# A change to a kernel

A Trainium2 kernel in raw Bass. Each change is traced through the code before it is run; then its result is given, and at the end why.

## The inputs

From the reference program:

~~~python
D_MODEL = 1024
BATCH = 1
SEQ = 256
DEPTH = 2
CHUNK = 64
HEAD_DIM = 64
ROPE_THETA = 10000.0
NORM_EPS = 1e-6
A_GROUPS = 4
A_WIDTH = A_GROUPS * HEAD_DIM
A_BLOCK = 128
B_Q_HEADS = 8
B_KV_HEADS = 2
B_WINDOW = 128
B_WIN_CHUNKS = B_WINDOW // CHUNK
C_HEADS = 4
C_LATENT = 128
C_IDX_HEADS = 4
C_IDX_DIM = 64
C_TOPK_MAX = 256
C_Q_BLOCK = 128
D_GROUPS = 4
D_GROUP_DIM = 64
D_WIDTH = D_GROUPS * D_GROUP_DIM
D_POOL_SIZES = (2, 4, 8, 16)
N_BRANCH = 4
FFN_HIDDEN = ((-(-8 * D_MODEL // 3) + 255) // 256) * 256
IN_SIZES = (
    2 * A_WIDTH,
    B_Q_HEADS * HEAD_DIM,
    B_KV_HEADS * HEAD_DIM,
    B_KV_HEADS * HEAD_DIM,
    C_HEADS * HEAD_DIM,
    C_LATENT,
    C_IDX_HEADS * C_IDX_DIM,
    C_IDX_DIM,
    C_IDX_HEADS,
    D_WIDTH,
    N_BRANCH * D_MODEL,
)
IN_WIDTH = int(sum(IN_SIZES))
kernel_name = 'hybrid_gated_streaming_block'
~~~

The reference program's inputs, by name, type and shape:

~~~text
x: float32 [1, 256, 1024]
positions: int32 [1, 256]
norm_mix: float32 [2, 1024]
w_in: float32 [2, 1024, 6340]
a_v_gain: float32 [2, 256]
a_w_spatial: float32 [2, 4, 128, 128]
a_b_spatial: float32 [2, 4, 128]
a_w_out: float32 [2, 256, 1024]
b_q_gain: float32 [2, 64]
b_k_gain: float32 [2, 64]
b_sinks: float32 [2, 8]
b_w_out: float32 [2, 512, 1024]
c_q_gain: float32 [2, 64]
c_k_gain: float32 [2, 64]
c_latent_gain: float32 [2, 128]
c_w_uk: float32 [2, 128, 64]
c_w_uv: float32 [2, 128, 64]
c_w_out: float32 [2, 256, 1024]
d_w_group: float32 [2, 4, 64, 64]
d_scale: float32 [2, 256]
d_w_out: float32 [2, 256, 1024]
w_o: float32 [2, 1024, 1024]
norm_ffn: float32 [2, 1024]
w_gate_up: float32 [2, 1024, 5632]
w_down: float32 [2, 2816, 1024]
~~~

## The kernel

This version passes the check below. Parts that the changes do not touch are left out, as marked.

~~~python
from contextlib import ExitStack
import numpy as np
import concourse.bass as bass
from concourse import mybir
F32 = mybir.dt.float32
F32R = mybir.dt.float32r
I32 = mybir.dt.int32
ALU = mybir.AluOpType
ACT = mybir.ActivationFunctionType
AX_X = mybir.AxisListType.X
P = 128
D_MODEL = 1024
SEQ = 256
# ... lines 14 to 22 left out
FFN = 2816
TB = SEQ // P
# ... lines 25 to 28 left out
N = 512
PIECES = 4
FC = 256
NF = FFN // FC
# ... lines 33 to 38 left out
PROJ = [("idx", C_LAT, C_ZD - C_LAT), ("kv", C_BK, N), ("bq", C_BQ, N), ("za", C_ZA, N), ("zd", C_ZD, 256)]
BRANCHES = ["A", "D", "B", "C"]
BRANCH_ID = {"A": 0, "B": 1, "C": 2, "D": 3}
OUT_K = {"A": 2, "B": 4, "C": 2, "D": 2}
PAIRS = -(-NF // 2)
def pair_of(j):
# ... lines 45 to 51 stand in the diff
        first[key] = len(units)
        units.extend(parts)
    for j, (name, _, _) in enumerate(PROJ):
        add(("proj", name), [("in", PROJ[j][1], PROJ[j][2], h) for h in range(2)])
    for b in BRANCHES:
        for c in range(2):
            col = C_ZG + BRANCH_ID[b] * D_MODEL + c * N
            add(("gate", b, c), [("in", col, N, h) for h in range(2)])
# ... lines 60 to 74 left out
UNITS, FIRST = plan_units()
NU = len(UNITS)
RING = 5
assert NU % RING == 0
SLOT = []
for kind, _, _, k in UNITS:
# ... lines 81 to 85 left out
ATTN = [("B", 0), ("B", 1), ("C", 0), ("C", 1)]
def turned_blocks(i):
    return 2 if ATTN[i][0] == "B" else ATTN[i][1] + 1
def main_uses():
    uses, pair = [], 0
    def chunk(name):
        nonlocal pair
        for tb in range(TB):
            uses.append(((*name, tb), 2 * pair + tb))
        pair = 1 - pair
    for name, _, _ in PROJ:
# ... lines 97 to 113 left out
def mixer_uses():
    def turned(stage):
        return [((stage, tb, h), (2 + h) if tb == 0 else h) for tb in range(TB) for h in range(2)]
    uses = turned("hT")
    uses += [(("latT",), 1), (("TI", 0), 2), (("TI", 1), 3), (("kv",), 0),
# ... lines 119 to 122 left out
    for i, (m, tb) in enumerate(ATTN):
        if i + 1 < len(ATTN):
            for k in range(2):
                uses.append((("S", i + 1, k), k))
        for k in range(turned_blocks(i)):
            uses.append((("T", i, k), 2 + k))
        uses.append((("Y", i), 3 if m == "B" else (0, 2)[tb]))
# ... lines 130 to 136 stand in the diff
    for name, bank in uses:
        at[name] = (bank, per[bank])
        per[bank] += 1
    return at, per
MAIN, MAIN_PER = numbered(main_uses())
MIX, MIX_PER = numbered(mixer_uses())
# ... lines 143 to 159 left out
QUARTER = 32
QUARTERS = P // QUARTER
MOVES = QUARTERS * QUARTERS
class Signal:
    def __init__(self, sem, per_layer, early=0):
        self.sem, self.per_layer, self.early = sem, per_layer, early
    def nth(self, l, n):
        return self.sem, l * self.per_layer + (n + self.early)
def trunk_kernel(nc, x, positions, norm_mix, w_in, a_v_gain, a_w_spatial, a_b_spatial, a_w_out,
# ... lines 169 to 172 left out
    with ExitStack() as ctx:
# ... lines 174 to 184 left out
        y_ac_hi = sb("y_ac_hi", [P, 2, SEQ], F32R)
        y_ac_lo = sb("y_ac_lo", [P, 2, SEQ], F32R)
        y_d_hi = sb("y_d_hi", [P, 2, SEQ], F32R)
        y_d_lo = sb("y_d_lo", [P, 2, SEQ], F32R)
        y_h_hi = sb("y_h_hi", [P, 4, SEQ], F32R)
        y_h_lo = sb("y_h_lo", [P, 4, SEQ], F32R)
        merged = sb("merged", [P, TB, D_MODEL])
# ... lines 192 to 207 left out
        logits = sb("logits", [P, 4, SEQ])
        probs = sb("probs", [P, 4, SEQ])
# ... lines 210 to 226 left out
        ident = sb("ident", [P, P])
# ... lines 228 to 247 left out
        mix = ctx.enter_context(nc.psum_tensor("mix", [P, 4, N], F32))
        early = []
        def signal(name, per_layer):
            return Signal(sem(name), per_layer)
# ... lines 252 to 268 left out
        place_free = signal("place_free", NU)
        main_full = [signal(f"main_full{b}", MAIN_PER[b]) for b in range(4)]
        main_drained = [signal_from_1(f"main_drained{b}", MAIN_PER[b]) for b in range(4)]
        mix_full = [signal(f"mix_full{b}", MIX_PER[b]) for b in range(4)]
        mix_drained = [signal_from_1(f"mix_drained{b}", MIX_PER[b]) for b in range(4)]
# ... lines 274 to 279 left out
        lat_normed = signal("lat_normed", 1)
        wt_masked = signal("wt_masked", 1)
        roped = {n: signal(f"roped_{n}", 1) for n in "IKQCJ"}
        za_squared = signal("za_squared", 2)
        gelu_arg = signal("gelu_arg", 2)
        gelu_tanh = signal("gelu_tanh", 2)
        gelu_ready = signal("gelu_ready", 2)
        v_normed = signal("v_normed", 1)
        ya_ready = signal("ya_ready", 1)
        y_hi = signal("y_hi", 2 + len(ATTN))
        indexed = signal("indexed", 2)
        merge_product = signal("merge_product", 16)
        row_max = signal("row_max", len(ATTN))
        exp_ready = signal("exp_ready", TB)
# ... lines 294 to 304 stand in the diff
        centred = sem("centred")
        averages = sem("averages")
        const_sin = sem("const_sin")
        gained_tables = {n: signal(f"gained_tables_{n}", 3) for n in "QKJ"}
        stored = sem("stored")
        alone_dve, alone_pe, alone_sp, alone_act = (sem(f"alone_{e}") for e in ("dve", "pe", "sp", "act"))
        def main_bank(*use):
            return MAIN[use][0]
        def mix_bank(*use):
            return MIX[use][0]
# ... lines 315 to 326 left out
        def mix_is_drained(l, *use):
            bank, n = MIX[use]
            return mix_drained[bank].nth(l, n + 1)
        def mix_is_free(l, *use):
            bank, n = MIX[use]
            return mix_drained[bank].nth(l, n)
# ... lines 333 to 368 left out
        def tok(tb):
            return slice(tb * P, (tb + 1) * P)
# ... lines 371 to 388 left out
                for tb in range(TB):
                    OUT_SLOT[b, c, tb] = AT["out", b] if OUT_K[b] == 2 else AT["out", b, c]
        WO = AT["wo", 0]
# ... lines 392 to 415 stand in the diff
        HEADS = {"I": (heads_a, roped_a), "K": (heads_b, roped_b), "Q": (heads_a, roped_a),
                 "C": (heads_c, roped_c)}
        gain_rows = lat_t[0:KT, 0:P]
        angle = logits[:, 0, 0:HD].rearrange("p (t k) -> p t k", t=TB)
        turns, reduced, whole = (logits[:, r, 0:2 * HD].rearrange("p (a t k) -> p a t k", a=2, t=TB) for r in (1, 2, 3))
        block = ctx.enter_context(nc.Block())
        @block.sync
        def _(sp):
            def load_positions():
                sp.dma_start(pos_i[:], positions[0].rearrange("(t p) -> p t", p=P),
                             allow_slow_non_contiguous=True).then_inc(pos_in, 16)
            def load_tokens(tb, h):
                cols = slice(h * N, (h + 1) * N)
                sp.dma_start(xs[:, tb, cols], x[0, tok(tb), cols]).then_inc(x_in[tb][h], 16)
            def load_unit(l, u):
                kind, a, b, h = UNITS[u]
                s = u % RING
                sp.wait_ge(*place_free.nth(l, u + 1)).then_inc(alone_sp, 1)
                rows = slice(h * PIECES * P, (h + 1) * PIECES * P)
# ... lines 435 to 460 left out
                elif kind == "gu":
                    for half in range(2):
                        c0 = half * FFN + a * FC
# ... lines 464 to 470 left out
            def load_gain(l):
                if l == 0:
                    sp.dma_start(gain_rows, norm_mix[0].rearrange("(k p) -> k p", p=P)).then_inc(gain_in.sem, 16)
                    return
                sp.wait_ge(*act_lo_ready.nth(l - 1, 4))
                sp.dma_start(g_mix[:], norm_mix[l].rearrange("(k p) -> p k", p=P),
                             allow_slow_non_contiguous=True).then_inc(gain_in.sem, 16)
            def load_params(l):
# ... lines 479 to 488 left out
                for dst, src in params:
                    sp.dma_start(dst, src, allow_slow_non_contiguous=True).then_inc(params_in.sem, 16)
            def load_late_params(l):
# ... lines 492 to 502 left out
                assert len(params) == N_LATE_PARAMS
                for dst, src in params:
                    sp.dma_start(dst, src, allow_slow_non_contiguous=True).then_inc(late_params_in.sem, 16)
            def load_middle(l):
                sp.wait_ge(*main_is_drained(l, "proj", "kv", 1))
                sp.dma_start(v_mid[0:CHUNK], v_b[CHUNK:P, 0]).then_inc(mid_in.sem, 16)
                sp.dma_start(v_mid[CHUNK:P], v_b[0:CHUNK, 1]).then_inc(mid_in.sem, 16)
            def move_pair(l, j, quarters):
                if quarters[0] == 0:
                    for f in pair_of(j):
                        for tb in range(TB):
                            sp.wait_ge(*mix_is_drained(l, "gu", f, tb))
                    if j > 0:
# ... lines 516 to 523 stand in the diff
            for l in range(DEPTH):
                load_unit(l, 0)
                load_unit(l, 1)
                if l > 0:
                    load_params(l)
                    load_late_params(l)
                for u in range(2, NU):
                    load_unit(l, u)
                    if (l, u) == (0, RING):
                        load_params(0)
                    if (l, u) == (0, RING + 2):
                        load_late_params(0)
                    if u == FIRST["gate", "A", 1] and l + 1 < DEPTH:
# ... lines 537 to 543 stand in the diff
            for tb in range(TB):
                for c in range(2):
                    sp.wait_ge(*main_drained[main_bank("dn", c, tb)].nth(DEPTH, 0))
                    cols = slice(c * N, (c + 1) * N)
                    sp.dma_start(out[0, tok(tb), cols], xs[:, tb, cols]).then_inc(stored, 16)
            sp.wait_ge(stored, 2 * TB * 16)
        @block.gpsimd
        def _(pool):
# ... lines 552 to 557 left out
            for s in range(RING):
                nc.gpsimd.memset(top8[:, s:s + 1], 0.0).then_inc(place_free.sem, 1)
            for k, signal_ in enumerate(early):
                nc.gpsimd.memset(junk[:, k:k + 1], 0.0).then_inc(signal_.sem, 1)
            nc.gpsimd.memset(ident[:], 0.0).then_inc(const_pool, 1)
# ... lines 563 to 584 left out
            nc.gpsimd.tensor_scalar(turns, turns, ROUNDER, None, ALU.subtract).then_inc(const_angles, 1)
# ... lines 586 to 606 left out
            assert done == ANGLE_STEPS
            def gain_tables(l, kind):
# ... lines 609 to 616 left out
                                        g_head[:, g:g + 1, :].to_broadcast([P, TB, HD]), ALU.mult
                                        ).then_inc(gained_tables[kind].sem, 1)
                for a in range(2):
# ... lines 620 to 625 stand in the diff
                for tile, width in ((pool_a, SEQ), (pool_b, P)):
                    nc.gpsimd.affine_select(out=tile[:], in_=tile[:], compare_op=ALU.is_ge, fill=0.0, base=0,
                                            pattern=[[0, len(D_POOLS)], [1, width]], channel_multiplier=-1
# ... lines 629 to 636 left out
            def centred_averages():
# ... lines 638 to 647 left out
                assert done == POOL_CONSTS
            for l in range(DEPTH):
                for name in NORMS:
                    if (l, name) == (0, "mix"):
                        bounded_averages()
                    else:
                        power(l, name)
                    for kind in {"lat": "KQ", "v": "J"}.get(name, ""):
# ... lines 656 to 661 stand in the diff
                act.wait_ge(const_angles, ANGLE_STEPS)
                nc.scalar.activation(sin_t[:, :, 1, :], reduced[:, 0], ACT.Sin).then_inc(const_sin, 1)
                nc.scalar.activation(cos_t[:, :, 0, :], reduced[:, 1], ACT.Sin).then_inc(const_sin, 1)
                act.wait_ge(const_sin, 2)
                nc.scalar.activation(sin_t[:, :, 0, :], sin_t[:, :, 1, :], ACT.Copy, scale=-1.0).then_inc(const_sin, 1)
                nc.scalar.activation(cos_t[:, :, 1, :], cos_t[:, :, 0, :], ACT.Copy).then_inc(const_sin, 1)
            def split(l, u, only=None):
                for half, a, b in halves_of(l, u):
                    if only in (None, half):
                        act.wait_ge(*unit_landed(l, u))
                        nc.scalar.activation(high(u)[:, a:b], arrived(u)[:, a:b], ACT.Copy).then_inc(hi_ready, 1)
# ... lines 673 to 675 left out
            def x_squares(l, name, tb):
# ... lines 677 to 679 left out
                else:
                    for h in range(2):
                        act.wait_ge(x_in[tb][h], 16)
                    for c in range(2):
                        act.wait_ge(*main_drained[main_bank("dn", c, tb)].nth(l, 0))
# ... lines 685 to 694 left out
            def high_gained(l, stage, tb, halves=range(2)):
                for h in halves:
                    act.wait_ge(*mix_is_drained(l, stage, tb, h))
# ... lines 698 to 705 left out
            def project_out(l, name, tb):
# ... lines 707 to 733 left out
                elif name == "bq":
                    act.wait_ge(*mix_is_full(l, "TI", 1))
                    nc.scalar.activation(heads_a[:, tb, :, :], z.rearrange("p (h d) -> p h d", d=HD),
                                         ACT.Copy, scale=r).then_inc(drained, 1)
# ... lines 738 to 741 left out
                elif name == "za":
                    nc.scalar.activation(za[:, tb, :], z, ACT.Copy, scale=r).then_inc(drained, 1)
# ... lines 744 to 746 left out
                else:
                    nc.scalar.activation(zd[:, tb, :], z[:, 0:256], ACT.Copy, scale=r).then_inc(drained, 1)
            def drain(l, dst, *use, src=None, func=ACT.Copy, scale=1.0):
                act.wait_ge(*mix_is_full(l, *use))
                nc.scalar.activation(dst, mix[:, mix_bank(*use), :] if src is None else src, func, scale=scale
                                     ).then_inc(mix_drained[mix_bank(*use)].sem, 1)
            def drain_pairs(l, name, first, banks, last_cols=N):
# ... lines 754 to 767 left out
            def exps(l, i):
                _, tb = ATTN[i]
# ... lines 770 to 772 left out
                if ATTN[i][0] == "B":
                    nc.scalar.activation(row[:, 3, :], row[:, 2, :], ACT.Exp)
                    for odd in range(2):
# ... lines 776 to 780 left out
                        e.then_inc(mix_drained[bank].sem, 1)
# ... lines 782 to 786 left out
            def y_high(l, dst, scale, *use, k=2, n=N):
                act.wait_ge(*mix_is_full(l, *use))
                src = mix[:, mix_bank(*use), 0:n]
                return nc.scalar.activation(dst, src.rearrange("p (k t) -> p k t", k=k), ACT.Copy, scale=scale)
            def steps(l, s):
# ... lines 792 to 801 left out
                if s == PE_AT["kv"]:
# ... lines 803 to 806 left out
                    act.wait_ge(*mix_is_drained(l, "kv"))
# ... lines 808 to 815 left out
                for tb in range(TB):
                    if s == PE_AT[f"idx{tb}"]:
                        if tb == 1:
                            act.wait_ge(*indexed.nth(l, 1))
                        for odd in range(2):
                            drain(l, logits[:, odd::2, 0:keys(tb)], "idx", tb, odd,
# ... lines 822 to 845 left out
                if s == PE_AT["yaT"]:
                    y_high(l, y_ac_hi[:], 0.5, "yaT").then_inc(y_hi.sem, 1)
                if s == PE_AT["ydT"]:
                    for odd in range(2):
                        part = slice(HD * odd, HD * odd + HD)
                        act.wait_ge(*mix_is_full(l, "ydT", odd))
                        for a in range(2):
                            e = nc.scalar.activation(y_d_hi[part, a, :],
                                                     mix[part, mix_bank("ydT", odd), a * SEQ:(a + 1) * SEQ],
                                                     ACT.Copy, scale=s_grp[part, a:a + 1])
                    e.then_inc(y_hi.sem, 1)
                for i, (m, tb) in enumerate(ATTN):
# ... lines 858 to 860 left out
                    if s == Y_AT[i]:
                        if i == 2:
                            act.wait_ge(*main_is_full(l, "out", "A", 1, 1))
                        k = 4 if m == "B" else 2
                        y_high(l, Y[m][0][:, 0:k, tok(tb)], 1.0, "Y", i, k=k, n=k * P).then_inc(y_hi.sem, 1)
                if s == WO:
# ... lines 867 to 882 stand in the diff
                            if f == 0 and tb == 0:
                                act.wait_ge(*scales_ready.nth(l, 2))
                            act.wait_ge(*mix_is_full(l, "gu", f, tb))
                            if f >= 2:
                                act.wait_ge(*mix_is_drained(l, "gu", f - 2, tb))
                            nc.scalar.activation(gates[:, tb, 0, FC * (f % 2):FC * (f % 2) + FC],
                                                 mix[:, mix_bank("gu", f, tb), 0:FC], ACT.Tanh,
                                                 scale=rs_half[:, 1, tb:tb + 1]).then_inc(ffn_tanh.sem, 1)
            for l in range(DEPTH):
                if l == 0:
                    act.wait_ge(warm_in, 1)
                    nc.scalar.activation(act_spare[:], rope_t[:, 0, 0:1], ACT.Copy).then_inc(alone_act, 1)
# ... lines 895 to 932 left out
        def _(dve):
# ... lines 934 to 949 left out
            def split(l, u, only=None):
                for half, a, b in halves_of(l, u):
                    if only in (None, half):
                        dve.wait_ge(*high_part(l, u, half))
                        nc.vector.tensor_tensor(low(u)[:, a:b], arrived(u)[:, a:b], high(u)[:, a:b].bitcast(F32),
                                                ALU.subtract).then_inc(lo_ready, 1)
            def gain_half(l, stage, tb, h):
# ... lines 957 to 961 left out
                nc.vector.tensor_tensor(by4(sq[:, h, :]), by4(mix[:, bank, :]),
                                        over_tokens(gain[:, 4 * h:4 * h + 4]), ALU.mult
                                        ).then_inc(mix_drained[bank].sem, 1)
# ... lines 965 to 969 left out
            def first_low(tb, h):
# ... lines 971 to 978 left out
                dve.wait_ge(*gained_low(0, "hT", tb, h)).then_inc(mix_drained[bank].sem, 1)
# ... lines 980 to 987 left out
            def averages_centred():
                dve.wait_ge(const_pool, POOL_CONSTS)
                for g, w in enumerate(D_POOLS):
                    at = pool_a[:, g, 0:w - 1]
                    nc.vector.tensor_tensor(at, at, ident[:, 0:w - 1], ALU.subtract).then_inc(centred, 1)
            def merged_low(l, tb):
                for h in range(2):
                    bank = mix_bank("mT", tb, h)
                    dve.wait_ge(*act_hi_ready.nth(l, 4 + 2 * tb + h + 1))
                    nc.vector.scalar_tensor_tensor(out=act_lo[:, 4 * h:4 * h + 4, tok(tb)], in0=by4(mix[:, bank, :]),
                                                   scalar=0.5, in1=act_hi[:, 4 * h:4 * h + 4, tok(tb)].bitcast(F32),
                                                   op0=ALU.mult, op1=ALU.subtract
                                                   ).then_inc(mix_drained[bank].sem, 1)
# ... lines 1001 to 1049 left out
            def index_scores(l, tb):
# ... lines 1051 to 1053 left out
                for odd in range(2):
                    dve.wait_ge(*mix_is_drained(l, "idx", tb, odd))
# ... lines 1056 to 1089 left out
            def gated(l):
# ... lines 1091 to 1098 left out
                ins.then_inc(mix_drained[bank].sem, 1)
            def softmax_in(l, i):
# ... lines 1101 to 1116 left out
                for odd in range(2):
                    bank = mix_bank("S", i, odd)
                    nc.vector.tensor_tensor(logits[:, odd::2, 0:keys(tb)], score_view(bank, tb),
                                            mask_c[:, mask_cols(tb)].unsqueeze(1).to_broadcast([P, 2, keys(tb)]),
                                            ALU.add).then_inc(mix_drained[bank].sem, 1)
                for odd in range(2):
                    dve.wait_ge(*mix_is_drained(l, "S", i, odd))
# ... lines 1124 to 1126 left out
            def softmax_out(l, i):
# ... lines 1128 to 1130 left out
                if m == "B":
                    for odd in range(2):
                        dve.wait_ge(*mix_is_drained(l, "S", i, odd))
# ... lines 1134 to 1147 left out
            def y_low(l, n, hi, lo, scale, *use, k=2, cols=N):
                bank = mix_bank(*use)
                dve.wait_ge(*y_hi.nth(l, n))
                nc.vector.scalar_tensor_tensor(out=lo, in0=mix[:, bank, 0:cols].rearrange("p (k t) -> p k t", k=k),
                                               scalar=scale, in1=hi.bitcast(F32), op0=ALU.mult, op1=ALU.subtract
                                               ).then_inc(mix_drained[bank].sem, 1)
# ... lines 1154 to 1168 left out
            def add_residual(l, *use):
                _, c, tb = use
# ... lines 1171 to 1174 left out
            def hidden(l, f, tb):
                bank = mix_bank("gu", f, tb)
                cols = slice(FC * (f % 2), FC * (f % 2) + FC)
                h = gates[:, tb, 1, cols]
                dve.wait_ge(*ffn_tanh.nth(l, 2 * f + tb + 1))
                step(l, nc.vector.scalar_tensor_tensor(out=h, in0=gates[:, tb, 0, cols], scalar=1.0,
                                                       in1=mix[:, bank, 0:FC], op0=ALU.add, op1=ALU.mult))
                for k in range(2):
                    part = slice(k * P, (k + 1) * P)
                    ins = nc.vector.scalar_tensor_tensor(out=hidden_at(f, k, tb), in0=by_quarters(h[:, part]),
                                                         scalar=ffn_scale[:, tb:tb + 1],
                                                         in1=by_quarters(mix[:, bank, FC + k * P:FC + (k + 1) * P]),
# ... lines 1187 to 1207 stand in the diff
                            [(c, tb) for c in range(2) for tb in range(TB)]
                    for c, tb in order:
                        if s == OUT_SLOT[b, c, tb] + 1 and b == "B":
# ... lines 1211 to 1228 left out
                if s == PE_AT["wT"] + 1:
                    dve.wait_ge(*mix_is_drained(l, "wT"))
# ... lines 1231 to 1276 left out
                if s == PE_AT["ydT"]:
                    dve.wait_ge(*y_hi.nth(l, 2))
                    for odd in range(2):
# ... lines 1280 to 1286 left out
                        ins.then_inc(mix_drained[bank].sem, 1)
                if s == PE_AT["yaT"]:
                    y_low(l, 1, y_ac_hi[:], y_ac_lo[:], 0.5, "yaT")
                for i, (m, tb) in enumerate(ATTN):
                    if s == Y_AT[i]:
                        k = 4 if m == "B" else 2
                        hi, lo = Y[m]
# ... lines 1294 to 1310 left out
                if s == WO + 5:
                    mean_of_sums(l, "ffn", D_MODEL)
                    scales(l, "ffn", 1)
# ... lines 1314 to 1330 stand in the diff
                count[0] = merges[0] = 0
                if l == 0:
                    dve.wait_ge(gain_turned, 1)
# ... lines 1334 to 1380 left out
        def _(pe):
            def segment(l, use, parts, tb, hi, lo, releases, first=True, last=True, needs=()):
# ... lines 1383 to 1387 left out
                else:
                    bank = mix_bank(*use)
                    dst, full = mix[:, bank, :], mix_full[bank].sem
                    if first:
                        pe.wait_ge(*mix_is_free(l, *use))
                seen = set()
                for n, (u, piece, k) in enumerate(parts):
# ... lines 1395 to 1405 left out
                    if n == 0 and -1 in releases:
                        ins.then_inc(place_free.sem, 1)
# ... lines 1408 to 1411 left out
                    elif n in releases:
                        ins.then_inc(place_free.sem, 1)
            def first_products(half, kind):
                bank = main_bank("proj", PROJ[0][0], 0)
                _, a, b = halves_of(0, 0)[half]
# ... lines 1417 to 1429 left out
            def turn(l, stage, tb, halves=range(2)):
                src = merged if stage == "mT" else xs
                for h in halves:
# ... lines 1433 to 1439 left out
                    else:
                        pe.wait_ge(*main_drained[main_bank("dn", h, tb)].nth(l, 0))
                    pe.wait_ge(*mix_is_free(l, stage, tb, h))
# ... lines 1443 to 1446 left out
                    ins.then_inc(mix_full[bank].sem, 1)
            def turn_pairs(l, name, first, tile, pairs):
                for k in range((pairs + 1) // 2):
                    use = (name, k) if name != "TC" else (name,)
                    bank = mix_bank(*use)
                    pe.wait_ge(*mix_is_free(l, *use))
# ... lines 1453 to 1457 left out
                    ins.then_inc(mix_full[bank].sem, 1)
            def scores(l, uses, tb, q_pair, k_pair):
                for odd in range(2):
                    pe.wait_ge(*mix_is_free(l, *uses, odd))
                for a in range(2):
                    for odd in range(2):
# ... lines 1464 to 1466 left out
                        if a == 1:
                            ins.then_inc(mix_full[bank].sem, 1)
            def attention(l, s):
                for i, (m, tb) in enumerate(ATTN):
                    if s == Y_AT[i]:
                        bank = mix_bank("Y", i)
                        for k in range(turned_blocks(i)):
                            pe.wait_ge(*mix_is_drained(l, "T", i, k))
                        if m == "B":
                            if i == 1:
                                pe.wait_ge(*mid_in.nth(l, 32))
                            pe.wait_ge(*mix_is_free(l, "Y", i)).then_inc(alone_pe, 1)
# ... lines 1479 to 1489 left out
                            ins.then_inc(mix_full[bank].sem, 1)
# ... lines 1491 to 1498 left out
                        ins.then_inc(mix_full[bank].sem, 1)
                for i, (m, tb) in enumerate(ATTN):
                    if s == S_AT[i]:
# ... lines 1502 to 1504 left out
                        for odd in range(2):
                            pe.wait_ge(*mix_is_free(l, "S", i, odd))
                        for kv in range(2):
                            for cc in range(2):
                                c = 2 * tb + cc
                                for odd in range(2):
# ... lines 1511 to 1520 left out
                                    if part == 3:
                                        ins.then_inc(mix_full[bank].sem, 1)
            def turn_probs(l, s):
                for i, (m, tb) in enumerate(ATTN):
                    if s == T_AT[i]:
                        pe.wait_ge(*probs_ready.nth(l, i + 1))
                        for k in range(turned_blocks(i)):
                            bank = mix_bank("T", i, k)
                            pe.wait_ge(*mix_is_free(l, "T", i, k)).then_inc(alone_pe, 1)
# ... lines 1530 to 1537 left out
            def steps(l, s):
                if s == PE_AT["wT"]:
                    bank = mix_bank("wT")
                    pe.wait_ge(*late_params_in.nth(l, late_params_in.per_layer))
                    pe.wait_ge(*mix_is_free(l, "wT"))
                    for g in range(A_GROUPS):
                        ins = nc.tensor.transpose(mix[:, bank, g * P:(g + 1) * P], w_sp[:, g, :], ident[:])
                    ins.then_inc(mix_full[bank].sem, 1)
                if s == PE_AT["latT"]:
                    bank = mix_bank("latT")
                    pe.wait_ge(*lat_normed.nth(l, 1))
                    pe.wait_ge(*mix_is_free(l, "latT"))
                    for tb in range(TB):
                        ins = nc.tensor.transpose(mix[:, bank, tb * P:(tb + 1) * P], lat[:, tb, :], ident[:])
                    ins.then_inc(mix_full[bank].sem, 1)
# ... lines 1553 to 1555 left out
                if s == PE_AT["kv"]:
                    bank = mix_bank("kv")
                    pe.wait_ge(*mix_is_drained(l, "latT"))
                    pe.wait_ge(*mix_is_free(l, "kv"))
# ... lines 1560 to 1562 left out
                    ins.then_inc(mix_full[bank].sem, 1)
# ... lines 1564 to 1572 left out
                if s == PE_AT["mixed"]:
# ... lines 1574 to 1578 left out
                    pe.wait_ge(*mix_is_free(l, "mixed"))
                    for a in range(2):
                        c0 = a * SEQ
# ... lines 1582 to 1589 left out
                    ins.then_inc(mix_full[bank].sem, 1)
                if s == PE_AT["ydT"]:
                    pe.wait_ge(*mix_is_drained(l, "mixed"))
                    for odd in range(2):
                        pe.wait_ge(*mix_is_free(l, "ydT", odd)).then_inc(alone_pe, 1)
                    for a in range(2):
                        for odd in range(2):
# ... lines 1597 to 1599 left out
                            if a == 1:
                                ins.then_inc(mix_full[bank].sem, 1)
                for tb in range(TB):
                    if s == PE_AT[f"idx{tb}"]:
                        for k in range(2):
                            pe.wait_ge(*mix_is_drained(l, "TI", k))
                        scores(l, ("idx", tb), tb, 0, 2)
                attention(l, s)
                if s == PE_AT["spatial"]:
# ... lines 1609 to 1611 left out
                    pe.wait_ge(*mix_is_free(l, "spatial"))
# ... lines 1613 to 1616 left out
                    ins.then_inc(mix_full[bank].sem, 1)
                if s == PE_AT["yaT"]:
                    bank = mix_bank("yaT")
                    pe.wait_ge(*mix_is_drained(l, "spatial"))
                    pe.wait_ge(*mix_is_free(l, "yaT"))
# ... lines 1622 to 1625 left out
                    ins.then_inc(mix_full[bank].sem, 1)
# ... lines 1627 to 1642 left out
            nc.tensor.matmul(big[:, 2, 0:KT], gain_rows, ident[0:KT, 0:KT], start=True, stop=True).then_inc(gain_turned, 1)
            for l in range(DEPTH):
# ... lines 1645 to 1680 left out
                for b in BRANCHES:
# ... lines 1682 to 1686 left out
                    hi, lo = Y[b]
                    if OUT_K[b] == 2:
# ... lines 1689 to 1691 left out
                        if b == "A":
                            pe.wait_ge(*mix_is_drained(l, "yaT"))
                        elif b == "D":
                            for odd in range(2):
                                pe.wait_ge(*mix_is_drained(l, "ydT", odd))
                        else:
                            pe.wait_ge(*mix_is_drained(l, "Y", 3))
# ... lines 1699 to 1705 left out
                    else:
                        for c in range(2):
                            unit = FIRST["out", b, c]
                            steps(l, AT["out", b, c])
                            if c == 0:
                                pe.wait_ge(*mix_is_drained(l, "Y", 1))
# ... lines 1712 to 1715 left out
                def wo(l, c, tb):
                    parts = [(u0 + 2 * c + h, piece, 4 * h + piece) for h in range(2) for piece in range(PIECES)]
                    releases = {(0, 0): {-1}, (0, 1): set(), (1, 0): {PIECES - 1}, (1, 1): {-1, PIECES - 1}}[tb, c]
                    needs = {PIECES * h: mix_is_drained(l, "mT", tb, h) for h in range(2)} if c == 0 else {}
# ... lines 1720 to 1726 left out
                def gate_up(l, f, tb, halves=(0, 1)):
                    unit = FIRST["gu", f]
                    for h in halves:
                        parts = [(unit + h, piece, 4 * h + piece) for piece in range(PIECES)]
                        releases = set()
                        if tb == 0 and h == 0 and UNITS[unit - 1][0] != "dn":
                            releases = {-1}
                        if tb == 1 and h == 0:
                            releases = {PIECES - 1}
# ... lines 1736 to 1756 stand in the diff
                                releases = {-1}
                            if (tb, c) == (1, 1) and f != DOWN_LAST[-1]:
                                releases = releases | {1}
                            parts = [(unit, 2 * k + c, k0 + k) for k in range(2)]
                            segment(l, ("dn", c, tb), parts, tb, hi, lo, releases, first=f == 0,
                                    last=f == DOWN_LAST[-1])
                gate_up(l, 0, 0, (0,))
                turn(l, "h2T", 1)
                gate_up(l, 0, 0, (1,))
                gate_up(l, 0, 1)
# ... lines 1767 to 1777 stand in the diff
                down(l, DOWN_LAST[0])
                down(l, first, [0])
                down(l, second, [0])
                down(l, first, [1])
                if l + 1 < DEPTH:
                    turn(l + 1, "hT", 0)
                down(l, second, [1])
# ... lines 1785 to 1801 left out
~~~

## The check

Each version is built for the chip and then run in the instruction-level simulator with its race detector on. The run must end, and the outputs must be finite and agree with the reference within bounds. A version can fail by a data race, a semaphore race, a deadlock, NaN or inf, wrong values, a read of memory that it has not written, or a refusal by the build. The simulator fills memory that was never written with NaN and refuses most reads of bytes that still belong to an earlier tile.

## Change 1, to the kernel above

~~~diff
--- before.py
+++ after.py
@@ -45,7 +45,7 @@
     return range(2 * j, min(2 * j + 2, NF))
 LAST = PAIRS - 1
 assert len(pair_of(LAST)) == 1
-DOWN_LAST = [NF - 1, NF - 3, NF - 2]
+DOWN_LAST = [NF - 3, NF - 2, NF - 1]
 def plan_units():
     units, first = [], {}
     def add(key, parts):
@@ -130,7 +130,6 @@
     uses += turned("mT") + turned("h2T")
     for f in range(NF):
         uses += [(("gu", f, tb), 2 * ((f + 1) % 2) + tb) for tb in range(TB)]
-    uses += [(("hid", tb), 2 * (NF % 2) + tb) for tb in range(TB)]
     return uses
 def numbered(uses):
     per, at = [0] * 4, {}
@@ -294,11 +293,11 @@
         probs_ready = signal("probs_ready", len(ATTN))
         merged_ready = signal("merged_ready", 4)
         ffn_tanh = signal("ffn_tanh", 2 * NF)
-        hid_moved = signal("hid_moved", 16 * MOVES * LAST)
-        hid_turned = signal("hid_turned", TB * LAST)
-        hid_hi = signal("hid_hi", TB * LAST)
-        hid_lo = signal("hid_lo", TB * LAST)
-        last_hi = signal("last_hi", TB)
+        hid_moved = signal("hid_moved", 16 * MOVES * (LAST - 1))
+        last_moved = {j: signal(f"last_moved_{j}", 16 * MOVES) for j in (LAST - 1, LAST)}
+        hid_turned = signal("hid_turned", TB * PAIRS)
+        hid_hi = signal("hid_hi", TB * PAIRS)
+        hid_lo = signal("hid_lo", TB * PAIRS)
         dve_step = signal("dve_step", DVE_STEPS)
         const_pool = sem("const_pool")
         const_angles = sem("const_angles")
@@ -392,24 +391,26 @@
         STEPS_FIRST = [AT["out", "A"], AT["out", "D"], WO, WO + 3]
         DN = {f: AT["dn", f] for f in range(NF)}
         HID_AT = {f: SLOT[FIRST["gu", f] + 2] for f in range(NF)}
-        MOVE_AT = {j: HID_AT[2 * j + 1] for j in range(LAST)}
-        TURN_AT = {j: MOVE_AT[j] + 3 for j in range(LAST)}
-        EVICT_AT = {j: MOVE_AT[j] + (5 if 0 < j < LAST - 1 else 4) for j in range(LAST)}
-        EVICT_AT[LAST] = DN[NF - 1] - 1
+        MOVE_AT = {j: HID_AT[pair_of(j)[-1]] for j in range(PAIRS)}
+        TURN_AT = {j: MOVE_AT[j] + (3 if j < LAST - 1 else 2) for j in range(PAIRS)}
+        EVICT_AT = {j: MOVE_AT[j] + (3 if j >= LAST - 1 else 5 if j else 4) for j in range(PAIRS)}
         STEPS_FIRST += [EVICT_AT[LAST - 1], EVICT_AT[LAST]]
-        assert all(DN[2 * j] > EVICT_AT[j] > TURN_AT[j] for j in range(LAST))
-        assert all(EVICT_AT[j] > DN[2 * j - 1] for j in range(1, LAST))
+        assert all(DN[2 * j] > EVICT_AT[j] > TURN_AT[j] for j in range(PAIRS))
+        assert all(EVICT_AT[j] > DN[2 * j - 1] for j in range(1, LAST - 1)) and EVICT_AT[LAST] > DN[2 * LAST - 3]
         def pair_rows(j, tb):
             return merged[:, tb, N * (j % 2):N * (j % 2) + N]
         def by_quarters(cols):
             return cols.rearrange("p (b c) -> p b c", b=QUARTERS)
         def hidden_at(f, k, tb):
             rows = pair_rows(f // 2, tb)
-            if f == NF - 1:
-                return by_quarters(rows[:, k * P:(k + 1) * P])
             return rows.rearrange("p (b f k c) -> p f k b c", b=QUARTERS, f=2, k=2)[:, f % 2, k]
-        hid_by_value = probs[:].rearrange("p (t x) (y c) -> p t (x y) c", t=TB, y=2)
         hid_t = probs_t
+        def hid_by_value(j):
+            return (logits if j == LAST else probs)[:].rearrange("p (t x) (y c) -> p t (x y) c", t=TB, y=2)
+        def stationary(j):
+            if j == LAST - 1:
+                return [(0, 2, y_ac_hi, y_ac_lo), (2, 2, y_d_hi, y_d_lo)]
+            return [(0, 2 * len(pair_of(j)), y_h_hi, y_h_lo)]
         def quarter(n):
             return slice(QUARTER * n, QUARTER * n + QUARTER)
         Y = {"A": (y_ac_hi, y_ac_lo), "C": (y_ac_hi, y_ac_lo), "D": (y_d_hi, y_d_lo), "B": (y_h_hi, y_h_lo)}
@@ -516,8 +517,8 @@
                         sp.wait_ge(*hid_turned.nth(l, TB * j))
                 for a in quarters:
                     for b in range(QUARTERS):
-                        c0 = N * (j % 2) + P * b
-                        sp.dma_start(hid_by_value[quarter(b), :, a, :], merged[quarter(a), :, c0:c0 + P]
+                        c0, n = N * (j % 2) + P * b, len(pair_of(j)) * 2 * QUARTER
+                        sp.dma_start(hid_by_value(j)[quarter(b), :, a, 0:n], merged[quarter(a), :, c0:c0 + n]
                                      ).then_inc(hid_moved.sem, 16)
             load_tokens(0, 0)
             load_gain(0)
@@ -537,7 +538,7 @@
                         load_gain(l + 1)
                     if u == FIRST["gate", "A", 0] + 2:
                         load_middle(l)
-                    for j in range(LAST):
+                    for j in range(LAST - 1):
                         for half in range(2):
                             if SLOT[u] == MOVE_AT[j] + RING - 1 + half:
                                 move_pair(l, j, range(2 * half, 2 * half + 2))
@@ -620,6 +621,18 @@
                     nc.gpsimd.tensor_tensor(sin_g[:, place, :, a, :], sin_t[:, :, a, :],
                                             g_head[:, g:g + 1, half * (1 - a):half * (2 - a)].to_broadcast([P, TB, half]),
                                             ALU.mult).then_inc(gained_tables[kind].sem, 1)
+            def move_pair(l, j, quarters):
+                if quarters[0] == 0:
+                    for f in pair_of(j):
+                        for tb in range(TB):
+                            pool.wait_ge(*mix_is_drained(l, "gu", f, tb))
+                    if j == LAST - 1:
+                        pool.wait_ge(*hid_turned.nth(l, TB * j))
+                for a in quarters:
+                    for b in range(QUARTERS):
+                        c0, n = N * (j % 2) + P * b, len(pair_of(j)) * 2 * QUARTER
+                        nc.gpsimd.dma_start(hid_by_value(j)[quarter(b), :, a, 0:n], merged[quarter(a), :, c0:c0 + n]
+                                             ).then_inc(last_moved[j].sem, 16)
             def bounded_averages():
                 done = POOL_ANGLES
                 pool.wait_ge(averages, N_AVERAGES)
@@ -656,6 +669,8 @@
                         gain_tables(l, kind)
                     if (l, name) == (0, "ck"):
                         centred_averages()
+                for j in (LAST - 1, LAST):
+                    move_pair(l, j, range(QUARTERS))
         @block.scalar
         def _(act):
             def tables():
@@ -867,16 +882,17 @@
                     high_merged(l, 0)
                 if s == WO + 3:
                     high_gained(l, "h2T", 0)
-                for j in range(LAST):
+                for j in range(PAIRS):
                     if s == EVICT_AT[j]:
-                        if j > 0:
+                        if j == LAST:
+                            act.wait_ge(*place_free.nth(l, RING + FIRST["dn", 2 * j - 3] + 1))
+                        elif 0 < j < LAST - 1:
                             act.wait_ge(*place_free.nth(l, RING + FIRST["dn", 2 * j - 1] + 1))
                         for tb in range(TB):
                             act.wait_ge(*hid_turned.nth(l, TB * j + tb + 1))
-                            nc.scalar.activation(y_h_hi[:, :, tok(tb)], hid_t[:, tb], ACT.Copy).then_inc(hid_hi.sem, 1)
-                if s == EVICT_AT[LAST]:
-                    for tb in range(TB):
-                        y_high(l, y_ac_hi[:, :, tok(tb)], 1.0, "hid", tb, n=FC).then_inc(last_hi.sem, 1)
+                            for k, n, hi, _ in stationary(j):
+                                e = nc.scalar.activation(hi[:, 0:n, tok(tb)], hid_t[:, tb, k:k + n], ACT.Copy)
+                            e.then_inc(hid_hi.sem, 1)
                 for f in range(NF):
                     if s == HID_AT[f]:
                         for tb in range(TB):
@@ -1187,21 +1203,21 @@
                                                          op0=ALU.mult, op1=ALU.mult)
                 ins.then_inc(mix_drained[bank].sem, 1)
             def turn_pair(l, j):
-                dve.wait_ge(*hid_moved.nth(l, 16 * MOVES * (j + 1)))
+                dve.wait_ge(*(hid_moved.nth(l, 16 * MOVES * (j + 1)) if j < LAST - 1 else
+                              last_moved[j].nth(l, 16 * MOVES)))
+                n = 2 * len(pair_of(j))
+                if j > 0:
+                    dve.wait_ge(*hid_lo.nth(l, TB * j))
                 for tb in range(TB):
-                    nc.vector.transpose(hid_t[:, tb].rearrange("p k (a q) -> p k a q", a=QUARTERS),
-                                        hid_by_value[:, tb].rearrange("p a (k c) -> p k a c", k=4)
+                    nc.vector.transpose(hid_t[:, tb, 0:n].rearrange("p k (a q) -> p k a q", a=QUARTERS),
+                                        hid_by_value(j)[:, tb, :, 0:n * QUARTER].rearrange("p a (k c) -> p k a c", k=n)
                                         ).then_inc(hid_turned.sem, 1)
             def hidden_low(l, j, tb):
                 dve.wait_ge(*hid_hi.nth(l, TB * j + tb + 1))
-                nc.vector.tensor_tensor(y_h_lo[:, :, tok(tb)], hid_t[:, tb], y_h_hi[:, :, tok(tb)].bitcast(F32),
-                                        ALU.subtract).then_inc(hid_lo.sem, 1)
-            def last_low(l, tb):
-                bank = mix_bank("hid", tb)
-                dve.wait_ge(*last_hi.nth(l, tb + 1))
-                nc.vector.tensor_tensor(y_ac_lo[:, :, tok(tb)], mix[:, bank, 0:FC].rearrange("p (k t) -> p k t", k=2),
-                                        y_ac_hi[:, :, tok(tb)].bitcast(F32), ALU.subtract
-                                        ).then_inc(mix_drained[bank].sem, 1)
+                for k, n, hi, lo in stationary(j):
+                    ins = nc.vector.tensor_tensor(lo[:, 0:n, tok(tb)], hid_t[:, tb, k:k + n],
+                                                  hi[:, 0:n, tok(tb)].bitcast(F32), ALU.subtract)
+                ins.then_inc(hid_lo.sem, 1)
             def steps(l, s):
                 for b in BRANCHES:
                     order = [(c, tb) for tb in range(TB) for c in range(2)] if OUT_K[b] == 2 else \
@@ -1314,17 +1330,15 @@
                     dve.wait_ge(*scales_ready.nth(l, 2))
                     step(l, nc.vector.tensor_tensor(ffn_scale[:], rs_half[:, 1, :],
                                                     rstd[:, NORMS.index("ffn"), 0:TB], ALU.mult))
-                for tb in range(TB):
-                    if s == EVICT_AT[LAST]:
-                        last_low(l, tb)
-                    for j in range(LAST):
-                        if s == EVICT_AT[j]:
+                for j in range(PAIRS):
+                    if s == EVICT_AT[j]:
+                        for tb in range(TB):
                             hidden_low(l, j, tb)
                 for f in range(NF):
                     if s == HID_AT[f]:
                         for tb in range(TB):
                             hidden(l, f, tb)
-                for j in range(LAST):
+                for j in range(PAIRS):
                     if s == TURN_AT[j]:
                         turn_pair(l, j)
             for l in range(DEPTH):
@@ -1736,21 +1750,13 @@
                         needs = {0: act_lo_ready.nth(l, 4 + 2 * tb + h + 1)} if f == 0 else {}
                         segment(l, ("gu", f, tb), parts, tb, act_hi, act_lo, releases, first=h == 0, last=h == 1,
                                 needs=needs)
-                def turn_last(l):
-                    for tb in range(TB):
-                        bank = mix_bank("hid", tb)
-                        pe.wait_ge(*mix_is_drained(l, "gu", NF - 1, tb))
-                        pe.wait_ge(*mix_is_free(l, "hid", tb))
-                        for k in range(2):
-                            ins = nc.tensor.transpose(mix[:, bank, k * P:(k + 1) * P],
-                                                      pair_rows(LAST, tb)[:, k * P:(k + 1) * P], ident[:])
-                        ins.then_inc(mix_full[bank].sem, 1)
                 def down(l, f, blocks=range(TB)):
                     unit = FIRST["dn", f]
-                    hi, lo, k0 = (y_ac_hi, y_ac_lo, 0) if f == NF - 1 else (y_h_hi, y_h_lo, 2 * (f % 2))
+                    parts_of = stationary(f // 2)
+                    _, _, hi, lo = parts_of[f % 2 if len(parts_of) > 1 else 0]
+                    k0 = 0 if len(parts_of) > 1 else 2 * (f % 2)
                     for tb in blocks:
-                        pe.wait_ge(*(mix_is_drained(l, "hid", tb) if f == NF - 1 else
-                                     hid_lo.nth(l, TB * (f // 2) + tb + 1)))
+                        pe.wait_ge(*hid_lo.nth(l, TB * (f // 2) + tb + 1))
                         for c in range(2):
                             releases = set()
                             if (tb, c) == (0, 0) and UNITS[unit - 1][0] != "dn":
@@ -1767,11 +1773,7 @@
                 for f in range(1, NF):
                     gate_up(l, f, 0)
                     gate_up(l, f, 1)
-                    if f == NF - 1:
-                        down(l, NF - 5)
-                        turn_last(l)
-                        down(l, NF - 4)
-                    elif f >= 4 and f % 2 == 0:
+                    if f >= 4 and f % 2 == 0:
                         for g in pair_of(f // 2 - 2):
                             down(l, g)
                 first, second = DOWN_LAST[1:]
~~~

### Trace

1. Hunks in order.
 - `DOWN_LAST` becomes [8, 9, 10] (NF = 11, PAIRS = 6, LAST = 5).
 - The PSUM use `("hid", tb)` leaves the `mix` numbering.
 - Semaphores: `hid_moved` covers pairs 0..3; `last_moved[4]` and `last_moved[5]` are new; `hid_turned`, `hid_hi` and `hid_lo` become 12 per layer; `last_hi` goes.
 - The step tables cover six pairs. `hidden_at` loses its special case. `hid_by_value(j)` selects `logits` for pair 5. `stationary(j)` puts pair 4 in `y_ac`/`y_d` and the others in `y_h`.
 - SP moves pairs 0..3; Pool moves pairs 4 and 5.
 - ACT and DVE eviction and turning are generalized.
 - PE loses `turn_last`, and `down` reads through `stationary`.

2. Step tables. The line that fills `SLOT` and the middle of `plan_units` are left out. The printed PE order implies this unit order from gu0, numbered from 0: gu0..gu4 0–9, dn0,1 10–11, gu5,6 12–15, dn2,3 16–17, gu7,8 18–21, dn4,5 22–23, gu9,10 24–27, dn6,7 28–29, then `DOWN_LAST` 30–32. Taking one step per unit:
 - HID_AT: f=1 at 4, 3 at 8, 5 at 14, 7 at 20, 9 at 26, 10 at 28.
 - TURN_AT: 7, 11, 17, 23, 28, 30.
 - EVICT_AT: 8, 13, 19, 25, 29, 31.
 - DN of the even f: 10, 16, 22, 28, 30, 32.
 Under the old table the same numbering gives EVICT[4] = 30 < DN[8] = 31, consistent with the old asserts. The new asserts hold: 10>8>7, 30>29>28, 32>31>30; 13>11, 19>17, 25>23; EVICT[5] = 31 > DN[7] = 29.

3. Removing "hid" from `mix`. It was the last use of banks 2 and 3 in a layer, one increment each by `last_low`. Both the use and `last_low`'s `mix_drained` increment are gone, and `MIX_PER` is computed from the list. gu10 has banks 2*(11%2)+tb = 2, 3. `turn(l + 1, "hT", 0)` waits `mix_is_free` on banks 2 and 3, now met by gu10's `hidden`. The counts stay in balance.

4. Layout of f=10. `rows.rearrange("p (b f k c) -> p f k b c")[:, 0, k]` writes columns 128b + 32k + c. The Pool move takes `n = 1*2*32 = 64` columns from `c0 = 512 + 128*b`, exactly these. The destination `logits` viewed as [128, 2, 4, 128] is written in `[quarter(b), :, a, 0:64]`, shape [32, 2, 64] on both sides. Over a and b every partition and every a is filled, and `turn_pair` reads only `0:n * QUARTER` = 64 columns. No unwritten byte is read. Its output `hid_t[:, tb, 0:2]` has shape [128, 2, 4, 32], matching the input. For pair 4, n = 128 and k = 4, as for the earlier pairs.

5. Could the move overwrite a live buffer? Pair 4 writes `probs`; Pool waits `hid_turned.nth(l, 8)`, so the turns of pairs 0..3 are done. Pair 5 writes `logits` with no wait of its own on that buffer. Earlier users include the attention softmax on DVE, the ACT drains and exps, and the start-up angles. Pool first waits `mix_is_drained(l, "gu", 10, tb)`, incremented by DVE long after softmax. ACT's reads precede `exps` results that DVE consumed, and also precede the tanh that `hidden` waits for; the PSUM page says ACT and DVE queues are strict FIFO. In layer 1, ACT rewrites `logits` after EVICT[5] of layer 0, which waited for all of pair 5's turns. Both directions have an order.

6. `merged` halves. f=8, 9 write half 0 at steps 22 and 26; pair 2's move from it was awaited at TURN[2] = 17. f=10 writes half 1 at step 28; pair 3's move was awaited at step 23. The same DVE stream holds both waits.

7. Completion counts. Each Pool move issues 16 DMAs adding 16 each, 256 in all, and DVE waits for the full 256*(l+1). The DMA page says only the full increment means the data has landed; the full sum satisfies this. Layer 1's increments follow gu drains that DVE issues after layer 0's wait, so they cannot meet it early. `hid_moved` has 1024 per layer, and pair 3 waits 1024.

8. `hid_t` reuse. `turn_pair(j)` waits `hid_lo.nth(l, 2*j)`: at j=5 it needs 10, and the tenth comes from `hidden_low(4)` at step 29, before step 30. `hidden_low` waits for `hid_hi`, so ACT's read is also over. The self-wait cannot block: every EVICT[j-1] precedes TURN[j].

9. Overwriting the stationary operands. At j=5, ACT waits `place_free.nth(l, RING + FIRST["dn", 7] + 1)`. dn7 is released by the final matmul of `down(7)`, since `(1,1)` adds `{1}`, and RING accounts for Pool's five initial increments. So `y_h` is no longer read. At j=4 there is no such wait, and `y_ac`/`y_d` were last read by the C and D projections. ACT does wait `hid_turned` 9 and 10, which follows `last_moved[4]`, which follows gu8/gu9 drains, which follow their matmuls. The TensorE page says matmuls finish in program order, and the projections precede gate_up. This closes. In the next layer ACT waits for a "yaT" or "ydT" product issued after `down`.

10. `down` indices: f=8 takes `parts_of[0]` = y_ac, k0 = 0; f=9 takes `parts_of[1]` = y_d, k0 = 0; f=10 takes y_h, k0 = 0; f=7 takes y_h, k0 = 2. `hid_t` slots 0, 1 are the even f and 2, 3 the odd, so the values match. PE waits `hid_lo` 2*(f//2)+tb+1; for f=10, tb=1 that is 12, the layer's last. Only the second of pair 4's two instructions per engine carries the increment; FIFO order on each engine covers the first. Accumulation still starts at f=0 and ends at `DOWN_LAST[-1]` = 10, for tb 0 before the next layer's `turn`.

11. Is there a wait cycle? DVE step 28 runs `hidden(10)` and then awaits pair 4's move, which needs gu8/gu9 drains (done at step 26) and `hid_turned` 8 (step 23). At step 29 ACT evicts pair 4. At step 30 DVE awaits pair 5's move, whose gu10 drain came at 28. At step 31 ACT awaits dn7's release, needing splits of unit 29 and `hid_lo` of pair 3 (step 25); both are earlier, even though STEPS_FIRST puts the eviction ahead of step 31's split. Unit 32 needs unit 27's place, freed by `down(6)`'s `{-1}`. Pool reaches its moves after all of the layer's norms, whose inputs precede the FFN. No cycle appears.

12. Legality: Pool's DMA is SBUF to SBUF without a cast, partitions only in dim 0. The two tensor inputs of each new DVE subtract start at partition 0. One semaphore is added net; the total is not printed.

13. Forecast: no fault found. The riskiest new access is Pool's write of `logits` for pair 5, closed by `pool.wait_ge(*mix_is_drained(l, "gu", f, tb))` together with in-order DVE and ACT. The residual risk is in the unprinted slot table and any unprinted use of a removed name. A pass is expected.

Verdict before the run: it passes the check (chance of passing: 87 in 100).

### Result

The version passed the check. It also gave the right result on a Trainium2 chip.

## Why change 1 passed

A near version failed with a semaphore race:

~~~text
SemaphoreRace: DVE (I-2639) waits for semaphore $175 last_moved >= 256, which can be met by Pool (I-756) (incremented it to 16), Pool (I-757) (incremented it to 32), Pool (I-758) (incremented it to 48), Pool (I-759) (incremented it to 64), Pool (I-760) (incremented it to 80), Pool (I-761) (incremented it to 96), Pool (I-762) (incremented it to 112), Pool (I-763) (incremented it to 128), Pool (I-764) (incremented it to 144), Pool (I-765) (incremented it to 160), Pool (I-766) (incremented it to 176), Pool (I-767) (incremented it to 192), Pool (I-768) (incremented it to 208), Pool (I-769) (incremented it to 224), Pool (I-770) (incremented it to 240), Pool (I-771) (incremented it to 256) and als [cut]
~~~

From that version to this one:

~~~diff
--- before.py
+++ after.py
@@ -295,5 +295,5 @@
         ffn_tanh = signal("ffn_tanh", 2 * NF)
         hid_moved = signal("hid_moved", 16 * MOVES * (LAST - 1))
-        last_moved = signal("last_moved", 16 * MOVES * 2)
+        last_moved = {j: signal(f"last_moved_{j}", 16 * MOVES) for j in (LAST - 1, LAST)}
         hid_turned = signal("hid_turned", TB * PAIRS)
         hid_hi = signal("hid_hi", TB * PAIRS)
@@ -633,5 +633,5 @@
                         c0, n = N * (j % 2) + P * b, len(pair_of(j)) * 2 * QUARTER
                         nc.gpsimd.dma_start(hid_by_value(j)[quarter(b), :, a, 0:n], merged[quarter(a), :, c0:c0 + n]
-                                             ).then_inc(last_moved.sem, 16)
+                                             ).then_inc(last_moved[j].sem, 16)
             def bounded_averages():
                 done = POOL_ANGLES
@@ -1205,6 +1205,8 @@
             def turn_pair(l, j):
                 dve.wait_ge(*(hid_moved.nth(l, 16 * MOVES * (j + 1)) if j < LAST - 1 else
-                              last_moved.nth(l, 16 * MOVES * (j - LAST + 2))))
+                              last_moved[j].nth(l, 16 * MOVES)))
                 n = 2 * len(pair_of(j))
+                if j > 0:
+                    dve.wait_ge(*hid_lo.nth(l, TB * j))
                 for tb in range(TB):
                     nc.vector.transpose(hid_t[:, tb, 0:n].rearrange("p k (a q) -> p k a q", a=QUARTERS),
~~~

The easiest place to break is the wait before pair 4's transpose. Pool issues pair 5's 16 moves without awaiting pair 4's: its `move_pair(l, 5, ...)` waits only for the `gu` 10 drains, and DVE issues `hidden(l, 10, tb)` ahead of `turn_pair(l, 4)`. So both pairs can be in flight together.

In the near version both incremented one `last_moved`, and DVE waited for 256 and then 512. The message lists I-756 to I-771, 16 increments of 16, and is then cut; the other increments are likely pair 5's. Engine shares of pair 5 could then fill the count while part of pair 4 is missing from `probs`. The DMA page gives the rule: two DMAs in flight must not share a semaphore under a partial count.

Here `last_moved = {j: signal(f"last_moved_{j}", 16 * MOVES) for j in (LAST - 1, LAST)}` gives each pair its own. 256 is then all of that pair's increments, and the next layer's cannot come early, since they follow `gu` drains that DVE issues after this wait.

SP's `hid_moved` is shared safely: for j > 0 pair j's moves wait for `hid_turned.nth(l, TB * j)`, so the previous pair's wait is already over, and layer 1's pair 0 follows `gu` drains that DVE issues after layer 0's wait.

The near diff also adds the `hid_lo` wait in `turn_pair`; the message shows nothing about it, and that wait alone was not run.

The trace in hindsight. The forecast was right. Step 7 decided it: 16 moves of 16 make 256, and DVE waits for all of it. That closes the count within a pair and between layers, but the step never says that pairs 4 and 5 can be in flight together, which is why the semaphores are two here; step 5 saw only that pair 5 waits for the `gu` 10 drains. Steps 2 and 11 rest on a unit order inferred around left-out `SLOT` lines, and step 9's release on left-out lines of `segment`. The pass settles step 12's doubt about the semaphore total and step 13's about names still in use.

To carry over. When moves of two tiles are issued from one queue without a wait between them, check that a wait for the first tile's count cannot be filled by the second's increments: one semaphore per tile in flight, or an issue that waits for the first tile's full count or for its consumer.
